# A change to a kernel

A Trainium2 kernel in raw Bass. Each change is traced through the code before it is run; then its result is given, and at the end why.

## The inputs

From the reference program:

~~~python
D_MODEL = 1024
BATCH = 1
SEQ = 1024
DEPTH = 1
DEC_BATCH = 1
DEC_SEQ = 64
PAST_LEN = 1024
CHUNK = 64
NORM_EPS = 1e-6
LOG_FLOOR = 1e-30
HG_HEADS = 4
HG_DK = 128
HG_DV = 128
HG_KW = HG_HEADS * HG_DK
HG_W = HG_HEADS * HG_DV
GLA_HEADS = 4
GLA_DK = 64
GLA_DV = 128
GLA_KW = GLA_HEADS * GLA_DK
GLA_W = GLA_HEADS * GLA_DV
GLA_GATE_RANK = 16
GLA_GATE_NORM = 16.0
IN_SPLITS = (HG_KW, HG_KW, HG_W, HG_W, GLA_KW, GLA_KW, GLA_W, GLA_W, GLA_GATE_RANK, D_MODEL, D_MODEL)
IN_COLS = sum(IN_SPLITS)
N_GROUPS = 4
EXPERTS_PER_GROUP = 8
N_EXPERTS = N_GROUPS * EXPERTS_PER_GROUP
TOPK_IN_GROUP = 2
D_EXPERT = 512
MOE_BLOCK = 128
kernel_name = 'hybrid_hgrn2_gla_hmoe_stream_step'
_drawn_inputs = setup_inputs
def setup_inputs(seed: int = 0) -> dict:
    key = jax.random.key(seed)
    ks = jax.random.split(key, 32)
    f32 = jnp.float32
    def nrm(k, shape, scale):
        return jax.random.normal(k, shape, f32) * scale
    D = D_MODEL
    return {
        'x_prompt': nrm(ks[0], (BATCH, SEQ, D), 1.0),
        'x_sample': nrm(ks[1], (DEC_BATCH, DEC_SEQ, D), 1.0),
        'c_prompt': nrm(ks[2], (BATCH, D), 1.0),
        'c_sample': nrm(ks[3], (DEC_BATCH, D), 1.0),
        'state_hgrn': nrm(ks[4], (DEPTH, DEC_BATCH, HG_HEADS, HG_DK, HG_DV), 0.5),
        'state_gla': nrm(ks[5], (DEPTH, DEC_BATCH, GLA_HEADS, GLA_DK, GLA_DV), 2.0),
        'w_ada': nrm(ks[6], (DEPTH, D, 6 * D), 0.5 * D ** -0.5),
        'b_ada': nrm(ks[7], (DEPTH, 6 * D), 0.02),
        'norm_mix': 1.0 + nrm(ks[8], (DEPTH, D), 0.02),
        'norm_ffn': 1.0 + nrm(ks[9], (DEPTH, D), 0.02),
        'w_in': nrm(ks[10], (DEPTH, D, IN_COLS), D ** -0.5),
        'hg_lb': nrm(ks[11], (DEPTH, HG_KW), 0.5),
        'hg_onorm': 1.0 + nrm(ks[12], (DEPTH, HG_DV), 0.02),
        'w_gk2': nrm(ks[13], (DEPTH, GLA_GATE_RANK, GLA_KW), GLA_GATE_RANK ** -0.5),
        'b_gk': nrm(ks[14], (DEPTH, GLA_KW), 0.1),
        'gla_onorm': 1.0 + nrm(ks[15], (DEPTH, GLA_DV), 0.02),
        'w_br_a': nrm(ks[16], (DEPTH, HG_W, D), HG_W ** -0.5),
        'w_br_b': nrm(ks[17], (DEPTH, GLA_W, D), GLA_W ** -0.5),
        'w_out': nrm(ks[18], (DEPTH, D, D), D ** -0.5),
        'w_rg': nrm(ks[19], (DEPTH, D, N_GROUPS), D ** -0.5),
        'b_rg': nrm(ks[20], (DEPTH, N_GROUPS), 0.01),
        'w_re': nrm(ks[21], (DEPTH, D, N_EXPERTS), D ** -0.5),
        'b_re': nrm(ks[22], (DEPTH, N_EXPERTS), 0.01),
        'w_e_gate': nrm(ks[23], (DEPTH, N_EXPERTS, D, D_EXPERT), D ** -0.5),
        'w_e_up': nrm(ks[24], (DEPTH, N_EXPERTS, D, D_EXPERT), D ** -0.5),
        'w_e_down': nrm(ks[25], (DEPTH, N_EXPERTS, D_EXPERT, D), D_EXPERT ** -0.5),
        'norm_final': 1.0 + nrm(ks[26], (D,), 0.02),
    }
def setup_inputs(seed=0):
    import zlib
    import numpy as np
    out = dict(_drawn_inputs(seed))
    spreads = {}
    factors = {'state_hgrn': 8.0,
     'norm_ffn': 5.388,
     'hg_onorm': 8.0,
     'gla_onorm': 8.0,
     'b_rg': 8.0,
     'b_re': 8.0,
     'norm_final': 2.776}
    for name, (base, spread) in spreads.items():
        noise = np.random.default_rng([zlib.crc32(name.encode()), seed]).standard_normal(out[name].shape)
        drawn = base * np.exp(spread * noise) if base else spread * noise
        out[name] = __import__('jax').numpy.asarray(drawn.astype(out[name].dtype))
    for name, factor in factors.items():
        out[name] = (out[name] * factor).astype(out[name].dtype)
    return out
~~~

## The kernel

This version passes the check below. Parts that the changes do not touch are left out, as marked.

~~~python
from contextlib import ExitStack
import numpy as np
import concourse.bass as bass
from concourse import mybir
F32 = mybir.dt.float32
F32R = mybir.dt.float32r
BF16 = mybir.dt.bfloat16
I32 = mybir.dt.int32
U32 = mybir.dt.uint32
ALU = mybir.AluOpType
ACT = mybir.ActivationFunctionType
AX = mybir.AxisListType
P = 128
D = 1024
KD = D // P
T_PROMPT = 1024
T_SAMPLE = 64
T = T_PROMPT + T_SAMPLE
# ... lines 19 to 39 left out
def hold(eng, stage):
    eng.sem_inc(stage.held, 1)
# ... lines 42 to 44 left out
class Stage:
# ... lines 46 to 52 left out
    def sb(self, name, shape, dtype=F32, side="left"):
        self.starts[name] = -(-self.nc.sbuf_base // 32) * 32
        return self.ctx.enter_context(self.nc.sbuf_tensor(f"{self.name}_{name}", shape, dtype, side=side))
    def over(self, name, other, start, shape, dtype=F32):
        return self.nc.alloc_sbuf_tensor_at(f"{self.name}_{name}", shape, dtype, offset=self.starts[other] + start)
    def psum(self, name, shape, dtype=F32):
        return self.ctx.enter_context(self.nc.psum_tensor(f"{self.name}_psum_{name}", shape, dtype))
    def sem(self, name):
        s = self.nc.alloc_semaphore(f"{self.name}_{name}")
        self.sems.append(s)
        return s
    def soft_sem(self, name):
        s = self.nc.alloc_semaphore(f"{self.name}_{name}")
        self.soft.append(s)
        return s
# ... lines 68 to 74 left out
def raise_to_start(sp, stage):
    for s in stage.sems:
# ... lines 77 to 81 left out
def condition(nc, a, mod_d, h_hi, h_lo, ident):
# ... lines 83 to 85 left out
    with Stage(nc, "c") as s:
# ... lines 87 to 111 left out
        w_in = [s.sem(f"w_in{i}") for i in range(4)]
        x_in = [s.sem(f"x_in{i}") for i in range(4)]
# ... lines 114 to 117 left out
        x_normed, x_turned, h_full, hi_done, lo_done = (
            s.sem("x_normed"), s.sem("x_turned"), s.sem("h_full"), s.sem("hi_done"), s.sem("lo_done"))
# ... lines 120 to 126 left out
        def _(sp):
# ... lines 128 to 130 left out
            for j in range(NA):
                if j >= 4:
                    reach(sp, ada_done, j - 3)
                sp.dma_start(w[:, j % 4], w_ada[:, :, j * AC:(j + 1) * AC]).then_inc(w_in[j % 4], 16)
                for t in {1: (0,), 2: (1,), 3: (2,)}.get(j, (j - 1,) if 4 <= j <= NT + 1 else ()):
                    src, n = rows_of(t)
                    if t >= 4:
                        reach(sp, x_normed, t - 3)
                    sp.dma_start(x[0:n, t % 4, :], src).then_inc(x_in[t % 4], 16)
# ... lines 140 to 145 left out
        def _(pool):
# ... lines 147 to 152 left out
            for t in range(NT + 1):
                t0, n = TILES[t]
                reach(pool, h_full, t + 1)
                nc.gpsimd.tensor_copy(h_hi[:, :, t0:t0 + n], hf[:, t % 2, :, 0:n]).then_inc(hi_done, 1)
        @block.scalar
        def _(act):
# ... lines 159 to 172 left out
            def normalise(t):
                src, n = rows_of(t)
# ... lines 175 to 205 left out
        def _(dve):
            dve.wait_ge(c_act, 3)
            nc.vector.scalar_tensor_tensor(out=c_sig[:, :], in0=c_rows[:, :], scalar=0.0, in1=c_tmp[:, :],
                                           op0=ALU.min, op1=ALU.subtract).then_inc(c_dve, 1)
# ... lines 210 to 234 left out
            def low_half(t):
                t0, n = TILES[t]
                reach(dve, hi_done, t + 1)
                nc.vector.tensor_tensor(h_lo[:, :, t0:t0 + n], hf[:, t % 2, :, 0:n],
                                        h_hi[:, :, t0:t0 + n].bitcast(F32), ALU.subtract).then_inc(lo_done, 1)
# ... lines 240 to 291 left out
def mixers(nc, a, h, h_hi, h_lo, m_hi, m_lo, merged, ident, mix_d, gate_d, outs, consts, ahead):
# ... lines 293 to 339 left out
    with Stage(nc, "x") as s:
        ones, mean, filled_in = s.sb("ones", [P, P]), s.sb("mean", [P, P]), s.sem("filled_in")
        w = s.sb("w", [P, 2, KD, P])
        w_hi, w_lo = s.sb("w_hi", [P, 2, KD, P], F32R), s.sb("w_lo", [P, 2, KD, P], F32R)
# ... lines 344 to 363 left out
        w_in = [s.sem(f"w_in{i}") for i in range(2)]
# ... lines 365 to 397 left out
        def _(sp):
# ... lines 399 to 401 left out
            for n, (u, name) in enumerate(loads):
# ... lines 403 to 405 left out
                sp.dma_start(w[:, n % 2], w_cols[:, :, col:col + P]).then_inc(w_in[n % 2], 16)
            def branch_weights(i):
                n = len(loads) + i
                sp.wait_ge(w_lo_done, n - 1)
                for half in range(2):
                    sp.dma_start(w[:, n % 2, half * NB:(half + 1) * NB], w_branch[half][:, :, i * P:(i + 1) * P]).then_inc(w_in[n % 2], 16)
            def gate_rows(i):
                for half in range(2):
                    sp.dma_start(gates[i][half][:, :], gate_d[i + half * KD]).then_inc(gate_in[i % 2], 16)
# ... lines 415 to 430 left out
            for i in range(3, KD):
# ... lines 432 to 438 left out
                if i >= 4:
                    sp.dma_start(ahead["w"][:, i - 4, :], w_out[:, i - 4, :]).then_inc(ahead["w_in"][i - 4], 16)
        @block.gpsimd
        def _(pool):
# ... lines 443 to 447 left out
            nc.gpsimd.tensor_tensor(lr_lo[:, :, :], lr_w[:, :, :], lr_hi[:, :, :].bitcast(F32), ALU.subtract).then_inc(lr_split, 1)
            for n in range(len(loads)):
# ... lines 450 to 452 left out
                nc.gpsimd.tensor_copy(w_hi[:, n % 2], w[:, n % 2]).then_inc(w_hi_done, 1)
            def branch_high(i):
                n = len(loads) + i
                pool.wait_ge(w_in[n % 2], 16 * (len(loads) // 2 + 2 * (i // 2 + 1)))
# ... lines 457 to 460 left out
                nc.gpsimd.tensor_copy(w_hi[:, n % 2], w[:, n % 2]).then_inc(w_hi_done, 1)
# ... lines 462 to 630 left out
        def _(act):
            nc.scalar.preload_act_table_set("natural_log_exp_and_others")
            def keep(u, name, c):
# ... lines 634 to 649 left out
                elif name == "q" and not HG[u]:
                    nc.scalar.activation(dst[:, c0:c0 + n], p_proj[:, e % 2, 0:n], ACT.Copy, scale=float(GLA_DK) ** -0.5).then_inc(proj_kept, 1)
                else:
                    nc.scalar.activation(dst[:, c0:c0 + n], p_proj[:, e % 2, 0:n], ACT.Copy).then_inc(proj_kept, 1)
            def xi_of(u, name):
                return G0[u] + int(name[1])
            def log_one_plus_part(part, src, dst, sem, n0):
                if part == 0:
                    nc.scalar.activation(dst[:, :], src[:, :], ACT.Abs).then_inc(sem, 1)
# ... lines 659 to 664 left out
            def log_one_plus(src, dst, sem, n0):
                for part in range(3):
                    log_one_plus_part(part, src, dst, sem, n0)
# ... lines 668 to 686 left out
            def ends(u):
# ... lines 688 to 693 left out
                nc.scalar.activation(eb_last[:, u % 2, NT:NT + 1], b[:, T - 1:T], ACT.Exp).then_inc(eb_done, 1)
# ... lines 695 to 724 left out
            def keep_output(u, j):
# ... lines 726 to 728 left out
                nc.scalar.activation(v[sub][:, t0:t0 + n], p_o[:, j % 2, 0:n], ACT.Copy).then_inc(o_kept, 1)
            def keep_tok(u, i):
# ... lines 731 to 733 left out
                nc.scalar.activation(tok[0:n, i % 2, 0:1 + SUB[u], :], p_tok[0:n, 0:(1 + SUB[u]) * P].rearrange("p (a c) -> p a c", c=P),
                                     ACT.Copy).then_inc(tok_kept, 1)
# ... lines 736 to 757 left out
            for c, (c0, n) in enumerate(COLS):
                reach(act, lr_done, c + 1)
                nc.scalar.activation(lr[:, c0:c0 + n], p_tok[0:RANK, 0:n], ACT.Copy).then_inc(lr_kept, 1)
# ... lines 761 to 894 left out
            for c, (c0, n) in enumerate(COLS):
                act.wait_ge(last_ready, c + 1)
                nc.scalar.activation(h_hi[:, LAST, c0:c0 + n], v[0][:, c0:c0 + n], ACT.Copy).then_inc(last_hi, 1)
            gate_x_out(u, NX[u] - 1)
            states_out(u)
            for i in range(KD):
                for c, (c0, n) in enumerate(COLS):
                    if i + 1 == KD:
                        act.wait_ge(piece_done, i * NC + c + 1)
                        nc.scalar.activation(m_hi[:, i, c0:c0 + n], merged[:, i, c0:c0 + n], ACT.Copy).then_inc(m_hi_done, 1)
                if i + 1 < KD:
                    act.wait_ge(piece_done, (i + 1) * NC)
                    nc.scalar.activation(m_hi[:, i, :], merged[:, i, :], ACT.Copy).then_inc(m_hi_done, 1)
            reach(act, state_out, 16 * (2 * NU))
        @block.vector
        def _(dve):
            V = nc.vector
            def decay_log(u):
                reach(dve, z_act, 3 * u + 3)
                V.scalar_tensor_tensor(out=t1[:, :], in0=(k[u % 2] if HG[u] else b)[:, :], scalar=0.0, in1=t1[:, :],
                                       op0=ALU.min, op1=ALU.subtract).then_inc(z_dve, 1)
            def decay_bound(u):
                kk = k[u % 2]
                reach(dve, z_dve, 3 * u + 1)
                if HG[u]:
                    V.tensor_tensor(kk[:, :], t1[:, :], kk[:, :], ALU.subtract).then_inc(z_dve, 1)
# ... lines 921 to 930 left out
            def level_diff(u, l):
# ... lines 932 to 935 left out
                V.tensor_tensor(ll[:, :, 0, :], r, bb[:, :, 0, :], ALU.subtract).then_inc(lev_diff, 1)
                V.tensor_tensor(ll[:, :, 1, :], bb[:, :, 1, :], r, ALU.subtract).then_inc(lev_diff, 1)
            def ends_diff(u):
                for c0, n, m in ((0, P, NT), (T_PROMPT, T_SAMPLE, 1)):
                    bb = b[:, c0:c0 + n * m].rearrange("p (m n) -> p m n", n=n)
                    V.tensor_tensor(ke[:, c0:c0 + n * m].rearrange("p (m n) -> p m n", n=n),
                                    bb[:, :, n - 1:n].broadcast_to([P, m, n]), bb, ALU.subtract).then_inc(ke_diff, 1)
            def query_low(u):
                reach(dve, q_act, 4 * N_HG[u] + 3)
                V.scalar_tensor_tensor(out=qe[:, :], in0=q[:, :], scalar=0.0, in1=qe[:, :],
                                       op0=ALU.min, op1=ALU.subtract).then_inc(q_dve, 1)
# ... lines 947 to 965 left out
            def gate_x(u, n_):
                xi = G0[u] + n_
                reach(dve, x_act, 4 * xi + 3)
                V.scalar_tensor_tensor(out=x[xi % 2][:, :], in0=x[xi % 2][:, :], scalar=0.0, in1=tg[:, :],
                                       op0=ALU.min, op1=ALU.subtract).then_inc(x_dve, 1)
            def gate_g(u, sub):
                reach(dve, g_act, 4 * (H0[u] + sub) + 3)
                V.scalar_tensor_tensor(out=tg[:, :], in0=g[sub][:, :], scalar=0.0, in1=tg[:, :],
                                       op0=ALU.min, op1=ALU.subtract).then_inc(g_dve, 1)
# ... lines 975 to 1011 left out
            def next_low():
# ... lines 1013 to 1017 left out
                V.tensor_tensor(w_lo[:, n % 2], w[:, n % 2], w_hi[:, n % 2].bitcast(F32), ALU.subtract).then_inc(w_lo_done, 1)
                low_no += 1
            def mix_low(n):
                row = MIX_ROWS[n]
                dve.wait_ge(mix_hi_done, n + 1)
                V.tensor_tensor(h_lo[:, row, :], land[:, row, :], h_hi[:, row, :].bitcast(F32), ALU.subtract).then_inc(mix_lo_done, 1)
# ... lines 1024 to 1034 left out
            def last_low(c):
                c0, n = COLS[c]
                dve.wait_ge(last_hi, c + 1)
                V.tensor_tensor(h_lo[:, LAST, c0:c0 + n], v[0][:, c0:c0 + n], h_hi[:, LAST, c0:c0 + n].bitcast(F32),
                                ALU.subtract).then_inc(last_lo, 1)
# ... lines 1040 to 1050 left out
            def merged_low(i, c0, n):
                dve.wait_ge(m_hi_done, i + 1 if n == T else i + 1 + [x for x, _ in COLS].index(c0))
                V.tensor_tensor(m_lo[:, i, c0:c0 + n], merged[:, i, c0:c0 + n], m_hi[:, i, c0:c0 + n].bitcast(F32),
                                ALU.subtract).then_inc(m_lo_done, 1)
# ... lines 1055 to 1151 left out
            for i in range(KD):
# ... lines 1153 to 1155 left out
                if i:
                    merged_low(i - 1, 0, T)
# ... lines 1158 to 1171 left out
def out_router(nc, a, mod_d, x2_d, h2_d, m_hi, m_lo, ident, consts, route, early, ahead):
    NTT = NT + 1
    eid, pos, wts, m_all = route["eid"], route["pos"], route["wts"], route["m_all"]
    with Stage(nc, "o") as s:
        w = ahead["w"]
        w_hi, w_lo = s.sb("w_hi", [P, KD, D], F32R), s.sb("w_lo", [P, KD, D], F32R)
        rows = s.sb("rows", [P, 2, 3, D])
        x, x2, h2 = s.sb("x", [P, 2, D]), s.sb("x2", [P, 2, D]), s.sb("h2", [P, 2, D])
        hT = s.sb("hT", [P, KD, P])
        stat = s.sb("stat", [P, 2, 8])
        w_r, b_r = s.sb("w_r", [P, KD, 36]), s.sb("b_r", [P, 36])
# ... lines 1183 to 1188 stand in the diff
        at_ready, table_done, tri_in = s.sem("at_ready"), s.sem("table_done"), s.sem("tri_in")
        w_in = ahead["w_in"]
        x_in, x2_out, h2_out = ([s.sem(f"{name}{i}") for i in range(2)] for name in ("x_in", "x2_out", "h2_out"))
        w_hi_done, w_lo_done = s.sem("w_hi_done"), s.sem("w_lo_done")
        rows_in, rows_scaled, small_in, ready = s.sem("rows_in"), s.sem("rows_scaled"), s.sem("small_in"), s.sem("ready")
        m_done, m_gated, x2_ready, sumsq, rstd_act, rstd_dve = (
            s.sem("m_done"), s.sem("m_gated"), s.sem("x2_ready"), s.sem("sumsq"), s.sem("rstd_act"), s.sem("rstd_dve"))
# ... lines 1196 to 1220 left out
        def _(sp):
            sp.dma_start(h2[:, 0, 0:P], a["shapes"][:, NMASK + P + 4 * (NT + 1):]).then_inc(tri_in, 16)
            ROW_ORDER, PARTS = [(g, i) for g in range(2) for i in range(3)], (2, 4, 3)
            def mod_rows(g, i):
                sp.dma_start(rows[:, g, i, :], mod_d[g:g + 1, PARTS[i] * D:(PARTS[i] + 1) * D].partition_broadcast(P)).then_inc(rows_in, 16)
            for g, i in ROW_ORDER[:2]:
                mod_rows(g, i)
            for k in range(4, KD):
                reach(sp, w_lo_done, k - 3)
                sp.dma_start(w[:, k % 4, :], w_out[:, k, :]).then_inc(w_in[k % 4], 16)
# ... lines 1231 to 1237 left out
            def store(t):
                t0, n = TILES[t]
                reach(sp, x2_ready, t + 1)
                sp.dma_start(x2_d[t0:t0 + n, :], x2[0:n, t % 2, :]).then_inc(x2_out[t % 2], 16)
                reach(sp, h2_ready, t + 1)
                sp.dma_start(h2_d[t0:t0 + n, :], h2[0:n, t % 2, :]).then_inc(h2_out[t % 2], 16)
            for t in range(NTT):
                src, n = x_rows(t)
                if t >= 2:
                    reach(sp, x2_ready, t - 1)
                sp.dma_start(x[0:n, t % 2, :], src).then_inc(x_in[t % 2], 16)
                if t >= 1:
                    store(t - 1)
            def weights(i):
                part, e, half = weight_order()[i]
                sp.dma_start(weight_rows(early["w"][i], part), weight_view(a, part, e, half)).then_inc(early["w_in"][i], 16)
            reach(sp, m_done, NTT)
# ... lines 1255 to 1257 left out
            for i in range(2, RING):
                weights(i)
            for i in range(2):
                reach(sp, x2_out[i], 16 * ((NTT + 1 - i) // 2))
                reach(sp, h2_out[i], 16 * ((NTT + 1 - i) // 2))
        @block.gpsimd
        def _(pool):
            nc.gpsimd.memset(m_before[:, :], 0.0).then_inc(ready, 1)
            nc.gpsimd.memset(ones_b[:, :], 1.0).then_inc(ready, 1)
            pool.wait_ge(tri_in, 16)
            nc.gpsimd.tensor_copy(tri_b[:, :], h2[:, 0, 0:P]).then_inc(ready, 1)
# ... lines 1269 to 1274 stand in the diff
                reach(act, w_in[k % 4], 16 * (k // 4 + 1))
                nc.scalar.activation(w_hi[:, k, :], w[:, k % 4, :], ACT.Copy).then_inc(w_hi_done, 1)
            def statistic(t):
                n = TILES[t][1]
                q = stat[0:n, t % 2]
                reach(act, x2_ready, t + 1)
                if t == 0:
                    act.wait_ge(ready, 6)
                if t >= 2:
                    reach(act, h2_ready, t - 1)
                    reach(act, h2_turned, t - 1)
                    reach(act, h2_out[t % 2], 16 * (t // 2))
                nc.scalar.activation(h2[0:n, t % 2, :], x2[0:n, t % 2, :], ACT.Square, scale=float(D) ** -0.5,
# ... lines 1288 to 1292 left out
            def keep_turned(t):
# ... lines 1294 to 1297 left out
                nc.scalar.activation(hT[:, :, 0:n], p_h[:, :, 0:n], ACT.Copy).then_inc(hT_ready, 1)
# ... lines 1299 to 1301 left out
                nc.scalar.activation(gap[:, ta:tb], gap[:, ta:tb], ACT.Exp).then_inc(gap_exp, 1)
                reach(act, diff_ready, b + 1)
                nc.scalar.activation(ratio[:, ta:tb], second[:, ta:tb], ACT.Exp).then_inc(ratio_ready, 1)
            for t in range(NTT):
                statistic(t)
# ... lines 1307 to 1313 stand in the diff
            steps = 0
            def step(ins):
                nonlocal steps
                ins.then_inc(routed, 1)
                steps += 1
                reach(dve, routed, steps)
            def residual(t):
                n, g = TILES[t][1], int(t == NT)
                reach(dve, m_done, t + 1)
# ... lines 1323 to 1326 left out
                reach(dve, x_in[t % 2], 16 * (t // 2 + 1))
                V.tensor_tensor(x2[0:n, t % 2, :], x2[0:n, t % 2, :], x[0:n, t % 2, :], ALU.add).then_inc(x2_ready, 1)
# ... lines 1329 to 1412 left out
            for k in range(KD):
                reach(dve, w_hi_done, k + 1)
                V.tensor_tensor(w_lo[:, k, :], w[:, k % 4, :], w_hi[:, k, :].bitcast(F32), ALU.subtract).then_inc(w_lo_done, 1)
# ... lines 1416 to 1443 left out
            step(V.memset(m_tile[TILES[NT][1]:P, NT, :], 0.0))
            count_tiles(m_all[:, :], NTT)
            add_table(1)
            step(V.scalar_tensor_tensor(out=tsum[:, 0, :], in0=tsum[:, 0, :], scalar=64.0, in1=tsum[:, 1, :],
# ... lines 1448 to 1454 stand in the diff
                t0, n = TILES[t]
                c = 512 * half
                if t >= 2 and half == 0:
                    reach(pe, m_gated, t - 1)
                for k in range(KD):
                    m = split_matmul(nc, p_m[0:n, t % 2, c:c + 512], (m_hi[:, k, t0:t0 + n], m_lo[:, k, t0:t0 + n]),
                                     (w_hi[:, k, c:c + 512], w_lo[:, k, c:c + 512]), k == 0, k == KD - 1)
                if half:
                    m.then_inc(m_done, 1)
# ... lines 1464 to 1510 left out
            m.then_inc(m_done, 1)
# ... lines 1512 to 1532 left out
F = 512
CAP = 128
RING = 8
NOVER = 2 * T // (CAP + 1)
NSLOT = NE * CAP + NOVER * P
EMPTY = 8192
SLOTS_AT = 18
def weight_order():
# ... lines 1541 to 1543 left out
    return [(part, e, half) for part, e in order + [("d", NE - 1)] for half in range(2)]
def half_rows(part, half):
    n = KD // 2 if part != "d" else F // P // 2
    return slice(half * n, (half + 1) * n)
def weight_view(a, part, e, half):
    name = {"g": "w_e_gate", "u": "w_e_up", "d": "w_e_down"}[part]
    return a[name][0][e].rearrange("(k p) f -> p k f", p=P)[:, half_rows(part, half), :]
def weight_rows(ap, part):
    return ap.rearrange("p (k f) -> p k f", k=KD // 2 if part != "d" else F // P // 2)
def experts(nc, a, mod_d, x2_d, outs, consts, route, table_d, h2_d, y_d, ident, early):
    N, KF, HALF = CAP, F // P, 512
    order = weight_order()
    place = {m: i for i, m in enumerate(order)}
    with Stage(nc, "e") as s:
        w, w_in = early["w"], early["w_in"]
# ... lines 1559 to 1566 stand in the diff
        p_x, p_y = s.psum("x", [P, KD, N]), s.psum("y", [P, D])
        p_g, p_u, p_h = s.psum("g", [P, F]), s.psum("u", [P, F]), s.psum("h", [P, KF, N])
        p_c = s.psum("c", [P, 512])
        NTT = NT + 1
        NK = 2 * NTT
        eid, pos = (route[x][:, :, :].rearrange("p t k -> p (t k)") for x in ("eid", "pos"))
# ... lines 1573 to 1576 left out
        hot = s.sb("hot", [P, NK, NE])
        first, base, slot, over = (s.sb(x, [P, NK]) for x in ("first", "base", "slot", "over"))
        dest = s.sb("dest", [P, NK], I32)
        before, owner = s.sb("before", [1, NOVER, NE]), s.sb("owner", [1, NOVER])
        whole = NSLOT // P * P
# ... lines 1582 to 1590 stand in the diff
        h_turned, h_hi_done, h_lo_done, y_kept = s.sem("h_turned"), s.sem("h_hi_done"), s.sem("h_lo_done"), s.sem("y_kept")
        listed, combined = s.sem("listed"), s.sem("combined")
        views = (a["w_e_gate"][0].rearrange("e (k p) f -> p e k f", p=P),
                 a["w_e_up"][0].rearrange("e (k p) f -> p e k f", p=P),
                 a["w_e_down"][0].rearrange("e (k p) d -> p e k d", p=P))
        FIRST, COUNT = NE * CAP, NOVER
        v = Stage(nc, "v")
        v_wg, v_wu = s.over("v_wg", "g_hi", 0, [P, KD, F]), s.over("v_wu", "g_lo", 0, [P, KD, F])
        v_wd = s.over("v_wd", "u_hi", 0, [P, KF, D])
        v_x, v_xT = s.over("v_x", "u_lo", 0, [N, D]), s.over("v_xT", "u_lo", 4 * D, [P, KD, N])
        v_act, v_y = s.over("v_act", "u_lo", 8 * D, [P, KF * N]), s.over("v_y", "u_lo", 12 * D, [N, D])
        v_tbl, v_src = s.sb("v_tbl", [N, COUNT], I32), s.sb("v_src", [N, COUNT], I32)
        v_gi, v_yi, v_load = s.sb("v_gi", [N, 1], I32), s.sb("v_yi", [N, 1], I32), s.sb("v_load", [1, 2], I32)
        v_w_in = [v.sem(f"{m}_in") for m in "gud"]
        v_tbl_in, v_src_ready, v_cleared = v.sem("tbl_in"), v.sem("src_ready"), v.sem("cleared")
        v_x_in, v_y_out = v.soft_sem("x_in"), v.soft_sem("y_out")
# ... lines 1607 to 1613 left out
        g2, nf, x3 = early["g2"], early["nf"], early["x2"]
        ys = s.over("ys", "g_hi", 0, [P, NTT, 2, D])
        y1, junk = s.over("y1", "d_lo", 0, [P, 3, D]), s.over("junk", "d_lo", 12 * D, [P, D])
        ALONE = 2
        diag, diag_last = s.over("diag", "xg", 0, [P, NT, 2, P]), s.sb("diag_last", [P, 2, P])
# ... lines 1619 to 1621 left out
        wts = route["wts"]
# ... lines 1623 to 1637 left out
        def _(sp):
            for i, (part, e, half) in enumerate(order):
# ... lines 1640 to 1643 left out
                sp.dma_start(staged(part, e, half), weight_view(a, part, e, half)).then_inc(w_in[i % RING], 16)
            for part, t in (("g", 0), ("u", NT // 2)):
                sp.wait_ge(lo_done[part], 2 * NE)
                sp.dma_start(early["x2_rows"][:, t:t + NT // 2, :],
                             x2_d[t * P:(t + NT // 2) * P, :].rearrange("(t p) d -> p t d", p=P)).then_inc(x2_in, 16)
            sp.wait_ge(lo_done["d"], 2 * NE - 2)
            sp.dma_start(x3[NT][0:T_SAMPLE], x2_d[T_PROMPT:T, :]).then_inc(x2_in, 16)
            for g in range(2):
                sp.dma_start(g2[:, g, :], mod_d[g:g + 1, 5 * D:6 * D].partition_broadcast(P)).then_inc(rows_in, 16)
            sp.dma_start(nf, a["norm_final"].rearrange("(o d) -> o d", o=1).partition_broadcast(P)).then_inc(rows_in, 16)
            n = number(sp)
            with sp.If(n > 0):
# ... lines 1656 to 1658 left out
                sp.dma_start(v_tbl[:, :], table_d[FIRST:FIRST + N * COUNT, :].rearrange("(e p) o -> p (e o)", p=N),
                             allow_slow_non_contiguous=True).then_inc(v_tbl_in, 16)
                with sp.Fori(0, n) as e:
                    who = sp.value_load(route["owner"][0:1, bass.ds(e, 1)], min_val=0, max_val=NE - 1)
                    for dst, view, sem, free in zip((v_wg, v_wu, v_wd), views, v_w_in, (v_g_done, v_u_done, v_y_done)):
                        sp.wait_ge(free, after(e))
                        hold(sp, v)
                        sp.dma_start(dst[:, :, :], view[:, bass.ds(who, 1)].rearrange("p e k f -> p (e k) f")).then_inc(sem, 16)
# ... lines 1667 to 1677 left out
        def _(pool):
            def gather(e):
                if e >= 2:
                    reach(pool, x_turned, e - 1)
                nc.gpsimd.indirect_dma_start(out=xg[:, e % 2, :], out_offset=None, in_=h2_d,
                                             in_offset=bass.IndirectOffsetOnAxis(ap=src[:, e:e + 1], axis=0),
                                             bounds_check=T - 1, oob_is_err=False).then_inc(x_in[e % 2], 16)
            def scatter(e):
                reach(pool, y_kept, e + 1)
                nc.gpsimd.indirect_dma_start(out=y_d, out_offset=bass.IndirectOffsetOnAxis(ap=tbl[:, e:e + 1], axis=0),
                                             in_=y[:, e % 2, :], in_offset=None,
                                             bounds_check=2 * T - 1, oob_is_err=False).then_inc(y_out[e % 2], 16)
            def spare(t):
                n = TILES[t][1]
                for k in range(2):
# ... lines 1693 to 1703 stand in the diff
            pool.dma_start(table_d[0:whole, :].rearrange("(p c) o -> p (c o)", p=P), empty[:, 0:whole // P]).then_inc(emptied, 16)
            if whole < NSLOT:
                pool.dma_start(table_d[whole:NSLOT, :].rearrange("(p c) o -> p (c o)", c=1), empty[0:NSLOT - whole, 0:1]).then_inc(emptied, 16)
            for e in range(NE):
                if e + 2 < NE:
                    gather(e + 2)
# ... lines 1710 to 1725 left out
            with pool.If(n > 0):
# ... lines 1727 to 1733 left out
                with pool.Fori(0, n) as e:
                    pool.wait_ge(v_x_in, arrived(e))
                    hold(pool, v)
                    nc.gpsimd.tensor_copy(v_gi[:, :], v_src[:, bass.ds(e, 1)]).then_inc(v_gi_ready, 1)
# ... lines 1738 to 1740 left out
                    nc.gpsimd.indirect_dma_start(out=v_x[:, :], out_offset=None, in_=h2_d,
                                                 in_offset=bass.IndirectOffsetOnAxis(ap=v_gi[:, 0:1], axis=0),
                                                 bounds_check=T - 1, oob_is_err=False).then_inc(v_x_in, 16)
                    pool.wait_ge(v_y_out, arrived(e))
                    hold(pool, v)
                    nc.gpsimd.tensor_copy(v_yi[:, :], v_tbl[:, bass.ds(e, 1)]).then_inc(v_yi_ready, 1)
# ... lines 1747 to 1749 left out
                    nc.gpsimd.indirect_dma_start(out=y_d, out_offset=bass.IndirectOffsetOnAxis(ap=v_yi[:, 0:1], axis=0),
                                                 in_=v_y[:, :], in_offset=None,
                                                 bounds_check=2 * T - 1, oob_is_err=False).then_inc(v_y_out, 16)
                pool.wait_ge(v_y_out, arrived(n))
            pool.wait_ge(tabled, NK * 16)
            for b in range(2):
                pool.wait_ge(y_out[b], arrived(NE // 2 - 1))
            pool.sem_inc(combined, 1)
        @block.scalar
        def _(act):
            nc.scalar.preload_act_table_set("natural_log_exp_and_others")
            def high(part, e, halves=(0, 1)):
                for half in halves:
                    i = place[part, e, half]
                    reach(act, w_in[i % RING], 16 * (i // RING + 1))
                    if e and half == 0:
                        reach(act, used[part], e)
                    nc.scalar.activation(his[part][:, half_rows(part, half), :], staged(part, e, half), ACT.Copy).then_inc(hi_done[part], 1)
            def x_high(e):
                reach(act, x_turned, e + 1)
                nc.scalar.activation(x_hi[:, :, :], p_x[:, :, :], ACT.Copy).then_inc(x_hi_done, 1)
            def silu(e):
                reach(act, g_done, e + 1)
                nc.scalar.activation(hid[:, :], p_g[0:N, :], ACT.Abs).then_inc(silu_act, 1)
# ... lines 1774 to 1777 left out
                if e + 1 < NE:
                    high("g", e + 1, (0,))
                reach(act, silu_dve, 2 * e + 1)
                nc.scalar.activation(hid[:, :], hid[:, :], ACT.Exp).then_inc(silu_act, 1)
            def hidden_high(e):
                reach(act, h_turned, e + 1)
                nc.scalar.activation(hid_hi[:, :, :], p_h[:, :, :], ACT.Copy).then_inc(h_hi_done, 1)
            def keep_y(e):
                reach(act, d_done, e + 1)
# ... lines 1787 to 1793 stand in the diff
                silu(e)
                if e + 1 < NE:
                    high("g", e + 1, (1,))
                    x_high(e + 1)
                    high("u", e + 1)
# ... lines 1799 to 1801 left out
                high("d", e)
            keep_y(NE - 1)
            n = number(act)
            with act.If(n > 0):
                with act.Fori(0, n) as e:
                    act.wait_ge(v_turned, after(e + 1))
                    act.wait_ge(v_u_done, after(e))
                    nc.scalar.activation(v_xT[:, :, :], p_x[:, :, :], ACT.Copy).then_inc(v_xT_ready, 1)
# ... lines 1810 to 1820 left out
                    nc.scalar.activation(v_y[:, :], p_y[0:N, :], ACT.Copy).then_inc(v_y_kept, 1)
            def scale_y(t):
                n = TILES[t][1]
                act.wait_ge(y_in[t], 16)
                nc.scalar.activation(y1[0:n, t % 3, :], ys[0:n, t, 0, :], ACT.Copy, scale=wts[0:n, t, 0:1]).then_inc(y_scaled, 1)
            def square(t):
# ... lines 1827 to 1830 left out
                nc.scalar.activation(junk[0:n, :], x3[t][0:n], ACT.Square, scale=float(D) ** -0.5,
# ... lines 1832 to 1847 left out
        def _(dve):
            V = nc.vector
            steps = 0
            def step(ins):
                nonlocal steps
# ... lines 1853 to 1859 stand in the diff
                return x.unsqueeze(2).broadcast_to([P, NK, NE])
            def bookkeeping(e):
                if e == 1:
                    dve.wait_ge(counted, 1)
                    dve.wait_ge(filled, 2)
                    step(V.tensor_copy(cnt[:, :], p_c[:, 0:NE]))
                    step(V.tensor_scalar(extra[:, :], cnt[:, :], float(CAP), None, ALU.is_gt))
                if 2 <= e < 2 + (T - CAP - 1) // P:
                    step(V.scalar_tensor_tensor(out=extra[:, :], in0=cnt[:, :], scalar=float(CAP + (e - 1) * P), in1=extra[:, :],
                                                op0=ALU.is_gt, op1=ALU.add))
                if e == 10:
                    step(V.tensor_tensor_scan(incl[:, :], ones[:, :], extra[:, :], 0.0, ALU.mult, ALU.add))
                    step(V.tensor_tensor(excl[:, :], incl[:, :], extra[:, :], ALU.subtract))
# ... lines 1873 to 1878 left out
                if e == 14:
                    step(V.scalar_tensor_tensor(out=base[:, :], in0=eid, scalar=float(CAP), in1=pos, op0=ALU.mult, op1=ALU.add))
                    step(V.scalar_tensor_tensor(out=slot[:, :], in0=first[:, :], scalar=float(P), in1=pos, op0=ALU.mult, op1=ALU.add))
                if e == 15:
                    step(V.scalar_tensor_tensor(out=slot[:, :], in0=slot[:, :], scalar=float(NE * CAP - CAP), in1=base[:, :],
                                                op0=ALU.add, op1=ALU.subtract))
                    step(V.tensor_scalar(over[:, :], pos, float(CAP), None, ALU.is_ge))
                if e == 16:
                    step(V.tensor_tensor(slot[:, :], slot[:, :], over[:, :], ALU.mult))
# ... lines 1888 to 1895 left out
                if e == SLOTS_AT + 2:
                    step(V.tensor_scalar(owner[:, :], owner[:, :], float(NE - 1), None, ALU.min))
                    step(V.tensor_copy(route["owner"][0:1, 0:NOVER], owner[:, :]))
                    V.tensor_copy(route["n_extra"][0:1, 0:1], incl[0:1, NE - 1:NE]).then_inc(listed, 1)
            def low(part, e, halves=(0, 1)):
                for half in halves:
                    rows = half_rows(part, half)
                    reach(dve, hi_done[part], 2 * e + half + 1)
                    V.tensor_tensor(los[part][:, rows, :], staged(part, e, half), his[part][:, rows, :].bitcast(F32),
                                    ALU.subtract).then_inc(lo_done[part], 1)
            def x_low(e):
                reach(dve, x_hi_done, e + 1)
                V.tensor_tensor(x_lo[:, :, :], p_x[:, :, :], x_hi[:, :, :].bitcast(F32), ALU.subtract).then_inc(x_lo_done, 1)
            def hidden(e):
                reach(dve, silu_act, 4 * e + 3)
                V.scalar_tensor_tensor(out=hid[:, :], in0=p_g[0:N, :], scalar=0.0, in1=hid[:, :],
                                       op0=ALU.min, op1=ALU.subtract).then_inc(silu_dve, 1)
                if e + 1 < NE:
                    low("g", e + 1, (0,))
                reach(dve, silu_act, 4 * e + 4)
                V.tensor_tensor(hid[:, :], hid[:, :], p_g[0:N, :], ALU.mult).then_inc(silu_dve, 1)
                reach(dve, silu_dve, 2 * e + 2)
                reach(dve, u_done, e + 1)
                V.tensor_tensor(hid[:, :], hid[:, :], p_u[0:N, :], ALU.mult).then_inc(hid_done, 1)
# ... lines 1920 to 1926 stand in the diff
                hidden(e)
                if e + 1 < NE:
                    low("g", e + 1, (1,))
                    x_low(e + 1)
                    low("u", e + 1)
                hidden_low(e)
                low("d", e)
                bookkeeping(e)
            n = number(dve)
            with dve.If(n > 0):
                dve.wait_ge(v_tbl_in, landed(1))
                V.tensor_scalar(v_src[:, :], v_tbl[:, :], 1, None, ALU.logical_shift_right).then_inc(v_src_ready, 1)
                with dve.Fori(0, n) as e:
                    dve.wait_ge(v_silu_act, after(e * 4 + 3))
                    V.scalar_tensor_tensor(out=v_act[:, :], in0=p_g[:, :], scalar=0.0, in1=v_act[:, :],
                                           op0=ALU.min, op1=ALU.subtract).then_inc(v_silu_dve, 1)
# ... lines 1943 to 1984 left out
        def _(pe):
            def turn_x(e):
                pe.wait_ge(x_in[e % 2], arrived(e // 2))
                if e:
                    reach(pe, x_lo_done, e)
                for k in range(KD):
                    m = nc.tensor.transpose(p_x[:, k, :], xg[:, e % 2, k * P:(k + 1) * P], ident[0:N, 0:N])
                m.then_inc(x_turned, 1)
            def gate_up(e):
                reach(pe, x_lo_done, e + 1)
                for part, p, done in (("g", p_g, g_done), ("u", p_u, u_done)):
                    if e:
                        reach(pe, hid_done, e)
                    for k in range(KD):
                        if k % (KD // 2) == 0:
                            reach(pe, lo_done[part], 2 * e + k // (KD // 2) + 1)
                        m = split_matmul(nc, p[0:N, :], (x_hi[:, k, :], x_lo[:, k, :]),
                                         (his[part][:, k, :], los[part][:, k, :]), k == 0, k == KD - 1)
                    m.then_inc(done, 1)
            def turn_hidden(e):
# ... lines 2005 to 2007 left out
                for f in range(KF):
                    m = nc.tensor.transpose(p_h[:, f, :], hid[:, f * P:(f + 1) * P], ident[0:N, 0:N])
                m.then_inc(h_turned, 1)
            def down(e):
# ... lines 2012 to 2014 left out
                for c in range(0, D, HALF):
                    for f in range(KF):
                        if c == 0 and f % (KF // 2) == 0:
                            reach(pe, lo_done["d"], 2 * e + f // (KF // 2) + 1)
# ... lines 2019 to 2028 stand in the diff
                    turn_x(e + 1)
                if e:
                    down(e - 1)
                turn_hidden(e)
            down(NE - 1)
            n = number(pe)
            with pe.If(n > 0):
                pe.wait_ge(v_cleared, after(1))
                pe.wait_ge(y_kept, NE)
                with pe.Fori(0, n) as e:
# ... lines 2039 to 2041 left out
                    for k in range(KD):
                        m = nc.tensor.transpose(p_x[:, k, :], v_x[:, k * P:(k + 1) * P], ident[0:N, 0:N])
                    m.then_inc(v_turned, 1)
                    pe.wait_ge(v_xT_ready, after(e + 1))
                    for w_, p, into, done in ((v_wg, p_g, v_w_in[0], v_g_done), (v_wu, p_u, v_w_in[1], v_u_done)):
                        pe.wait_ge(into, landed(e + 1))
                        pe.wait_ge(v_hid_ready, after(e))
                        for f in range(KF):
                            for k in range(KD):
                                m = nc.tensor.matmul(p[:, f * N:(f + 1) * N], w_[:, k, f * P:(f + 1) * P], v_xT[:, k, :],
# ... lines 2052 to 2057 left out
                    for c in range(0, D, 512):
                        for f in range(KF):
                            m = nc.tensor.matmul(p_y[0:N, c:c + 512], v_act[:, f * N:(f + 1) * N], v_wd[:, f, c:c + 512],
                                                 start=(f == 0), stop=(f == KF - 1))
# ... lines 2062 to 2087 left out
def program(nc, a, outs, scratch):
    with Stage(nc, "all") as s:
# ... lines 2090 to 2097 left out
        NTT = NT + 1
        route = {"eid": s.sb("eid", [P, NTT, 2]), "pos": s.sb("pos", [P, NTT, 2]), "wts": s.sb("wts", [P, NTT, 2]),
                 "m_all": s.sb("m_all", [P, NE], BF16), "tbl": s.sb("tbl", [P, NE], I32), "src": s.sb("src", [P, NE], I32),
# ... lines 2101 to 2113 left out
        m_hi = nc.alloc_sbuf_tensor_at("mg_hi", [P, KD, T], F32R, offset=MERGED_AT)
        m_lo = nc.alloc_sbuf_tensor_at("mg_lo", [P, KD, T], F32R, offset=MERGED_AT + 4 * KD * T)
        merged = nc.alloc_sbuf_tensor_at("mg_sum", [P, KD, T], F32, offset=MERGED_AT + 4 * KD * T)
        assert nc.sbuf_top == MERGED_AT + 8 * KD * T
        wo = Stage(nc, "wo")
        ahead = {"w": nc.alloc_sbuf_tensor_at("wo_ring", [P, 4, D], F32, offset=MERGED_AT - 16 * D),
                 "w_in": [wo.sem(f"w_in{i}") for i in range(4)]}
        with Stage(nc, "h") as h:
            h_hi = h.sb("hi", [P, KD, T], F32R)
            h_lo = h.sb("lo", [P, KD, T], F32R)
            condition(nc, a, scratch["mod"], h_hi, h_lo, ident)
            rows = {kind: tuple(x.rearrange("l b h k v -> (l b h k) v") for x in o)
                    for kind, o in (("hg", (outs[2], outs[4])), ("gla", (outs[3], outs[5])))}
            mixers(nc, a, h, h_hi, h_lo, m_hi, m_lo, merged, ident, scratch["mix"], scratch["gate"], rows, consts,
                   ahead)
# ... lines 2129 to 2135 stand in the diff
                wo.sb("fence", [P, 4 * D], side="right")
                out_router(nc, a, scratch["mod"], scratch["x2"], scratch["h2"], m_hi, m_lo, ident, consts, route, early, ahead)
                wo.clear()
            x2_rows = m.over("x2", "hi", 0, [P, NT, D])
            rest = m.over("rows", "lo", 0, [P, 4, D])
            early.update(x2=[x2_rows[:, t, :] for t in range(NT)] + [rest[:, 0, :]], x2_rows=x2_rows, g2=rest[:, 1:3, :], nf=rest[:, 3, :])
            experts(nc, a, scratch["mod"], scratch["x2"], outs, consts, route, scratch["table"], scratch["h2"], scratch["y"], ident, early)
            m.clear()
OUTPUTS = [(1, T_PROMPT, D), (1, T_SAMPLE, D), (1, 1, HG_HEADS, HG_DK, DV), (1, 1, GLA_HEADS, GLA_DK, DV),
           (1, 1, HG_HEADS, HG_DK, DV), (1, 1, GLA_HEADS, GLA_DK, DV)]
SCRATCH = {"mod": ((2, 6 * D), F32), "mix": ((8, P, T), F32), "gate": ((16, P, T), F32), "x2": ((T, D), F32), "h2": ((T, D), F32),
           "y": ((2 * T, D), F32), "table": ((NSLOT, 1), I32)}
def kernel(**inputs):
# ... lines 2149 to 2157 left out
    scratch = {n: nc.dram_tensor(f"scratch_{n}", shape, dtype).ap() for n, (shape, dtype) in SCRATCH.items()}
# ... lines 2159 to 2161 left out
~~~

## The check

Each version is built for the chip and then run in the instruction-level simulator with its race detector on. The run must end, and the outputs must be finite and agree with the reference within bounds. A version can fail by a data race, a semaphore race, a deadlock, NaN or inf, wrong values, a read of memory that it has not written, or a refusal by the build. The simulator fills memory that was never written with NaN and refuses most reads of bytes that still belong to an earlier tile. The race detector takes semaphore waits and drains, with what follows from them, as order. Queue order serves between TensorE's matmuls and transposes, except in the row-tile case below; on another engine it does not order a compute instruction's write after an earlier compute instruction's read, whatever the distance. It also counts as data races, when nothing orders them, two engines on one PSUM bank and 32-partition quadrant, reads included; two matmuls from different row tiles of one tiling mode into one bank and quadrant; and two Pool instructions in which different Q7 cores both read or both write the same 16 partitions, the cores being counted from each operand's start partition. A wait on an engine's compute instruction covers its earlier compute instructions. Most reads of SBUF or PSUM bytes last written under another tensor's name are refused, padding included.

## Change 1, to the kernel above

~~~diff
--- before.py
+++ after.py
@@ -1183,6 +1183,10 @@
         m_tile, m_before = s.sb("m_tile", [P, NTT, NE], BF16), s.sb("m_before", [P, NE], BF16)
         tri_b, ones_b = s.sb("tri_b", [P, P], BF16), s.sb("ones_b", [P, P], BF16)
         p_m, p_h = s.psum("m", [P, 2, D]), s.psum("h", [P, KD, P])
+        g_hi, g_lo = s.over("g_hi", "w_hi", 0, [P, KD, F], F32R), s.over("g_lo", "w_hi", 4 * KD * F, [P, KD, F], F32R)
+        xg, tokens_at = s.over("xg", "x", 0, [CAP, 2, D]), s.starts["x"]
+        src_ready, cleared = s.sem("src_ready"), s.sem("cleared")
+        early["at"] = {"g_hi": s.starts["w_hi"], "g_lo": s.starts["w_hi"] + 4 * KD * F, "xg": tokens_at}
         at, digits = s.sb("at", [P, 2, 2, P], BF16), s.sb("digits", [P, 2, 2, 2, NE], BF16)
         BATCHES = [(0, 6), (6, NTT)]
         p_l, p_r = s.psum("l", [P, 512]), s.psum("r", [P, 512])
@@ -1269,6 +1273,16 @@
             nc.gpsimd.memset(m_all[:, :], 0.0).then_inc(ready, 1)
             nc.gpsimd.memset(eid[:, :, :], 0.0).then_inc(ready, 1)
             nc.gpsimd.memset(pos[:, :, :], 0.0).then_inc(ready, 1)
+            pool.wait_ge(x2_ready, NTT)
+            nc.gpsimd.memset(xg[:, :, :], 0.0).then_inc(cleared, 1)
+            pool.wait_ge(cleared, 1)
+            for i in range(2):
+                pool.wait_ge(h2_out[i], 16 * ((NTT + 1 - i) // 2))
+            pool.wait_ge(src_ready, 1)
+            for e in range(2):
+                nc.gpsimd.indirect_dma_start(out=xg[:, e, :], out_offset=None, in_=h2_d,
+                                             in_offset=bass.IndirectOffsetOnAxis(ap=route["src"][:, e:e + 1], axis=0),
+                                             bounds_check=T - 1, oob_is_err=False).then_inc(early["x_in"][e], 16)
         @block.scalar
         def _(act):
             for k in range(KD):
@@ -1307,7 +1321,14 @@
                 keep_turned(t)
                 if t == BATCHES[0][1]:
                     soft(0)
+            def first_high(half):
+                act.wait_ge(early["w_in"][half], 16)
+                act.wait_ge(m_done, NTT)
+                nc.scalar.activation(g_hi[:, half_rows("g", half), :], weight_rows(early["w"][half], "g"),
+                                     ACT.Copy).then_inc(early["g_hi_done"], 1)
+            first_high(0)
             soft(1)
+            first_high(1)
         @block.vector
         def _(dve):
             V = nc.vector
@@ -1448,7 +1469,11 @@
                                         op0=ALU.mult, op1=ALU.add))
             step(V.tensor_scalar(tsum[:, 1, :], tsum[:, 0, :], -1.0, float(EMPTY), ALU.mult, ALU.add))
             step(V.tensor_copy(route["tbl"][:, :], tsum[:, 1, :]))
-            step(V.tensor_scalar(route["src"][:, :], route["tbl"][:, :], 1, None, ALU.logical_shift_right))
+            V.tensor_scalar(route["src"][:, :], route["tbl"][:, :], 1, None, ALU.logical_shift_right).then_inc(src_ready, 1)
+            for half in range(2):
+                dve.wait_ge(early["g_hi_done"], half + 1)
+                V.tensor_tensor(g_lo[:, half_rows("g", half), :], weight_rows(early["w"][half], "g"),
+                                g_hi[:, half_rows("g", half), :].bitcast(F32), ALU.subtract).then_inc(early["g_lo_done"], 1)
         @block.tensor
         def _(pe):
             def project(t, half):
@@ -1559,8 +1584,10 @@
         tbl, src = route["tbl"], route["src"]
         g_hi, g_lo = s.sb("g_hi", [P, KD, F], F32R), s.sb("g_lo", [P, KD, F], F32R)
         u_hi, u_lo = s.sb("u_hi", [P, KD, F], F32R), s.sb("u_lo", [P, KD, F], F32R)
-        d_hi, d_lo = s.sb("d_hi", [P, KF, D], F32R), s.sb("d_lo", [P, KF, D], F32R)
-        xg, y = s.sb("xg", [N, 2, D]), s.sb("y", [N, 2, D])
+        d_hi = s.sb("d_hi", [P, KF, D], F32R)
+        y, xg = s.sb("y", [N, 2, D]), s.sb("xg", [N, 2, D])
+        d_lo = s.sb("d_lo", [P, KF, D], F32R)
+        assert all(s.starts[name] == start for name, start in early["at"].items())
         x_hi, x_lo = s.sb("x_hi", [P, KD, N], F32R), s.sb("x_lo", [P, KD, N], F32R)
         hid = s.sb("hid", [N, F])
         hid_hi, hid_lo = s.sb("hid_hi", [P, KF, N], F32R), s.sb("hid_lo", [P, KF, N], F32R)
@@ -1582,9 +1609,9 @@
         filled, counted, placed, slots_ready, emptied, tabled, valued = (
             s.sem("filled"), s.sem("counted"), s.sem("placed"), s.sem("slots_ready"), s.soft_sem("emptied"), s.soft_sem("tabled"),
             s.sem("valued"))
-        cleared = s.sem("cleared")
-        x_in, y_out = ([s.soft_sem(f"{x}{i}") for i in range(2)] for x in ("x_in", "y_out"))
-        hi_done, lo_done = ({m: s.sem(f"{m}_{x}_done") for m in "gud"} for x in ("hi", "lo"))
+        x_in, y_out = early["x_in"], [s.soft_sem(f"y_out{i}") for i in range(2)]
+        hi_done, lo_done = ({m: s.sem(f"{m}_{x}_done") for m in "ud"} for x in ("hi", "lo"))
+        hi_done["g"], lo_done["g"] = early["g_hi_done"], early["g_lo_done"]
         x_turned, x_hi_done, x_lo_done = s.sem("x_turned"), s.sem("x_hi_done"), s.sem("x_lo_done")
         g_done, u_done, d_done = s.sem("g_done"), s.sem("u_done"), s.sem("d_done")
         silu_act, silu_dve, hid_done = s.sem("silu_act"), s.sem("silu_dve"), s.sem("hid_done")
@@ -1693,11 +1720,6 @@
                     nc.gpsimd.indirect_dma_start(out=table_d, out_offset=bass.IndirectOffsetOnAxis(ap=dest[0:n, 2 * t + k:2 * t + k + 1], axis=0),
                                                  in_=value[0:n, t, k:k + 1], in_offset=None,
                                                  bounds_check=NSLOT - 1, oob_is_err=False).then_inc(tabled, 16)
-            pool.wait_ge(cleared, 1)
-            gather(0)
-            nc.gpsimd.memset(xg[:, 1, :], 0.0).then_inc(cleared, 1)
-            pool.wait_ge(cleared, 2)
-            gather(1)
             nc.gpsimd.memset(empty[:, :], EMPTY).then_inc(valued, 1)
             nc.gpsimd.iota(value[:, :, :], pattern=[[2 * P, NTT], [1, 2]], base=0, channel_multiplier=2).then_inc(valued, 1)
             pool.wait_ge(valued, 2)
@@ -1787,7 +1809,6 @@
                 if e >= 2:
                     act.wait_ge(y_out[e % 2], arrived(e // 2 - 1))
                 nc.scalar.activation(y[:, e % 2, :], p_y[0:N, :], ACT.Copy).then_inc(y_kept, 1)
-            high("g", 0)
             x_high(0)
             high("u", 0)
             for e in range(NE):
@@ -1853,7 +1874,6 @@
                 ins.then_inc(placed, 1)
                 steps += 1
                 reach(dve, placed, steps)
-            V.memset(xg[:, 0, :], 0.0).then_inc(cleared, 1)
             V.memset(ones_b[:, :], 1.0).then_inc(filled, 1)
             V.memset(ones[:, :], 1.0).then_inc(filled, 1)
             def experts_of(x):
@@ -1920,7 +1940,6 @@
             def hidden_low(e):
                 reach(dve, h_hi_done, e + 1)
                 V.tensor_tensor(hid_lo[:, :, :], p_h[:, :, :], hid_hi[:, :, :].bitcast(F32), ALU.subtract).then_inc(h_lo_done, 1)
-            low("g", 0)
             x_low(0)
             low("u", 0)
             for e in range(NE):
@@ -2019,10 +2038,9 @@
                         m = split_matmul(nc, p_y[0:N, c:c + HALF], (hid_hi[:, f, :], hid_lo[:, f, :]),
                                          (d_hi[:, f, c:c + HALF], d_lo[:, f, c:c + HALF]), f == 0, f == KF - 1)
                 m.then_inc(d_done, 1)
+            turn_x(0)
             pe.wait_ge(filled, 2)
             nc.tensor.matmul(p_c[:, 0:NE], ones_b[:, :], route["m_all"][:, :], start=True, stop=True).then_inc(counted, 1)
-            pe.wait_ge(cleared, 2)
-            turn_x(0)
             for e in range(NE):
                 gate_up(e)
                 if e + 1 < NE:
@@ -2129,7 +2147,8 @@
         with Stage(nc, "mg") as m:
             m.starts.update(hi=MERGED_AT, lo=MERGED_AT + 4 * KD * T)
             m.sb("fence", [P, 2 * KD * T], side="right")
-            early = {"stage": m, "w_in": [m.sem(f"w_in{i}") for i in range(RING)],
+            early = {"stage": m, "w_in": [m.sem(f"w_in{i}") for i in range(RING)], "x_in": [m.sem(f"x_in{i}") for i in range(2)],
+                     "g_hi_done": m.sem("g_hi_done"), "g_lo_done": m.sem("g_lo_done"),
                      "w": [ring[:, i, :] for ring in [m.over(f"ring_{x}", x, 0, [P, RING // 2, 2048]) for x in ("hi", "lo")]
                            for i in range(RING // 2)]}
             with wo:
~~~

### Trace

1. Hunks in order.
- 1183: stage `o` gains `g_hi`, `g_lo` laid over `w_hi`, `xg` over `x`, semaphores `src_ready` and `cleared`, and `early["at"]`.
- 1269: Pool clears `xg` and gathers tokens for experts 0 and 1.
- 1307: ACT makes `g_hi` around `soft(1)`.
- 1448: DVE signals `src_ready` and makes `g_lo`.
- 1559: `d_lo`, `y`, `xg` are reordered in stage `e`, with an address assert.
- 1582: `x_in`, `hi_done["g"]`, `lo_done["g"]` come from `early`; `cleared` goes.
- 1693, 1787, 1853, 1920: the old gathers, `high("g", 0)`, the memsets and `low("g", 0)` go.
- 2019: `turn_x(0)` moves ahead of the count matmul.
- 2129: stage `mg` owns the new semaphores.

2. Does the assert hold? In `o`, `w_hi` takes 8*1024*4 = 32768 bytes, `w_lo` 32768, `rows` 2*3*1024*4 = 24576. So `x` starts 90112 after `w_hi`. In `e`, `g_hi`, `g_lo`, `u_hi`, `u_lo`, `d_hi` take 16384 each, 81920, and `y` takes 8192, so `xg` starts at 90112. `g_lo` is at 16384 = 4*KD*F in both. All sizes are multiples of 32, and both stages open under the same left-hand allocations as printed. The assert holds.

3. May ACT overwrite `w_hi` with `g_hi`? The readers of `w_hi` are DVE (making `w_lo`) and the PE projections. ACT has `act.wait_ge(m_done, NTT)`, with NTT = 9. `m.then_inc(m_done, 1)` follows each tile's second half, so nine means every projection is over, and those waited on the low halves made by DVE. `g_lo` spans bytes 16384 to 32767 of `w_hi`, still inside it. DVE writes it after `g_hi_done` reaches half+1, hence after `m_done`. Ordered.

4. Are the ring halves there? `act.wait_ge(early["w_in"][half], 16)` covers slots 0 and 1. SP issues them in lines left out (1255 to 1257), after `reach(sp, m_done, NTT)`. DVE reads the same slot through `g_hi_done`, which follows ACT's wait. Half 0 has rows 0 to 3, half 1 rows 4 to 7. The subtract has SBUF operands only, all 128 partitions, so its inputs share a start quadrant.

5. May Pool clear `xg` over `x`? `x` is written by SP's loads and read by the DVE add which increments `x2_ready`. `pool.wait_ge(x2_ready, NTT)` waits for the ninth; each add waited on its load. The memset is followed by `cleared >= 1`. For h2, `h2_out[0]` must reach 80 (tiles 0, 2, 4, 6, 8) and `h2_out[1]` 64 (tiles 1, 3, 5, 7), so all DRAM rows have landed. `src_ready` orders the offsets. The index is EMPTY shifted, 4096, for an empty place, above T-1, so the row stays zero. No race and no NaN here.

6. Does the changed order block an engine? DVE's last step on `src` now increments only `src_ready`. Then it waits for `g_hi_done` 1 and 2. ACT's `first_high(0)` needs only weights and `m_done`. `soft(1)` needs DVE work placed before these waits. `first_high(1)` follows. SP's weights need nothing from the new instructions in the printed lines. No cycle shows.

7. Do the semaphore counts still agree in `e`? `g_hi_done` and `g_lo_done` are 2 each after `o`. Expert 0 needs `reach(pe, lo_done["g"], 1)` then 2; expert 1's `high` brings `hi_done` to 3 and 4, and `low("g", 1)` waits for 2*1+half+1, 3 and 4. The last expert, 31, ends at 64 = 2*NE. `x_in[0]` gets one gather in `o` for expert 0 and then expert 2 and so on. `arrived` and the soft kind's clearing are in left-out lines, so the change from `soft_sem` to `sem` cannot be settled. `cleared` in `e` has no printed user left: its two waits and three clears are removed together.

8. Who wrote the bytes that `e` reads, and under what name? `over` calls `alloc_sbuf_tensor_at(f"{self.name}_{name}", ...)`, so the gathers in stage `o` write the tensor `o_xg`. Stage `e` creates a separate tensor by `s.sb("xg", [N, 2, D])`, named `e_xg`. The removed lines were the only writes under `e_xg` for experts 0 and 1: both memsets, `gather(0)` and `gather(1)`. Next on PE comes `turn_x(0)`, with `nc.tensor.transpose(p_x[:, k, :], xg[:, e % 2, ...], ...)`. Its `xg` is `e_xg`, and its bytes were last written as `o_xg`. The check refuses most reads of bytes last written under another tensor's name.

9. Could `xg` in `e` be rebound to the old tensor? The printed allocation line makes a new one, and `early` carries `"at"` with plain numbers only, not tensor handles. The ring `early["w"]` and `ahead["w"]`, by contrast, are passed as handles and keep their name. The assert compares addresses, which says nothing of names. The question stays open only against the unseen line that defines `his`, and that does not concern `xg`.

10. Does the same hold for the weights? ACT wrote `o_g_hi` and DVE `o_g_lo`. With `high("g", 0)` and `low("g", 0)` gone, `gate_up(0)` reads `his["g"][:, k, :]` and `los["g"][:, k, :]`. Those maps are in left-out lines; `g_hi` and `g_lo` in that stage are `e_g_hi` and `e_g_lo`, so a second refused read would follow.

11. Later overlays: `diag` over `xg` is NT*2*P*4 = 8192 bytes and fits. `y1` over `d_lo` takes 12288 and `junk` 4096 at 12288, ending at 16384. Both fit after the move.

12. Weighing: addresses, order and counts agree in every place that can be traced. The remaining fault is met on every schedule: the first transpose of `turn_x(0)` reads under `e_xg` what was written under `o_xg`. It comes before the matmuls on the weights. The forecast is a refused read of another tensor's data. The remaining doubt is over the unseen semaphore classes and how the name rule treats equal addresses.

Verdict before the run: it reads memory that it has not written, or goes out of bounds (chance of passing: 12 in 100).

### Result

The version read memory that it had not written, or went out of bounds.

~~~text
RuntimeError: Attempt to read data for sbuf tensor e_g_hi (id: 98) accessed memory that's potentially conflicting with
  - o_g_hi_10215 (line 57, 
~~~

## Trying a fix

Steps 8 and 10 found it. The message, cut after "line 57,", names `e_g_hi` (id: 98) as read and `o_g_hi_10215` as the conflict. The repair here hands on the written handles; `e_g_lo` and `e_xg` carry the same slip of name, so all three are mended.

~~~diff
--- before.py
+++ after.py
@@ -1188,4 +1188,5 @@
         src_ready, cleared = s.sem("src_ready"), s.sem("cleared")
         early["at"] = {"g_hi": s.starts["w_hi"], "g_lo": s.starts["w_hi"] + 4 * KD * F, "xg": tokens_at}
+        early.update(g_hi=g_hi, g_lo=g_lo, xg=xg)
         at, digits = s.sb("at", [P, 2, 2, P], BF16), s.sb("digits", [P, 2, 2, 2, NE], BF16)
         BATCHES = [(0, 6), (6, NTT)]
@@ -1589,4 +1590,5 @@
         d_lo = s.sb("d_lo", [P, KF, D], F32R)
         assert all(s.starts[name] == start for name, start in early["at"].items())
+        g_hi, g_lo, xg = early["g_hi"], early["g_lo"], early["xg"]
         x_hi, x_lo = s.sb("x_hi", [P, KD, N], F32R), s.sb("x_lo", [P, KD, N], F32R)
         hid = s.sb("hid", [N, F])
~~~

Stage `e` now reads and rewrites the three buffers under the names that stage `o` wrote. Its own allocations still reserve the space and supply `starts`, as the fences do for `wo_ring` and `m_ring`, so no total changes. The maps behind `his` and `los` likely follow the rebinding. A semaphore fault from moving `x_in` out of the soft kind could still be hidden, which keeps the chance moderate to good. Chance of passing: 73 in 100.

The patched version passed the check.

The run confirms that the renamed access satisfies the check; it was not run on a chip. The patch only quiets the check: addresses, instructions and waits stay, and nothing is given up. No other place shows the slip. "and supply `starts`, as the fences do" is false: `m.starts.update(...)` gives `hi` and `lo`, and its rings are `mg_ring_hi` and `mg_ring_lo`, since `over` puts the stage's name "mg" in front. The order of `his` and `los` was a guess at left-out lines.

## Why change 1 failed

The deciding rule is in the check's text: for most reads, the name under which bytes were last written must be the name under which they are read. Before the change, `high("g", 0)`, `low("g", 0)` and the clears and gathers in stage `e` wrote under that stage's own names.

The assert already held the addresses equal, and the printed waits order writers before readers. A chip should thus read the right bytes, so only the checker objects.

The trace in hindsight. The forecast was right. Steps 8 and 10 decided it.

Step 12 is false in "the first transpose of `turn_x(0)` reads under `e_xg`" as the fault met first: by PE order that transpose precedes `gate_up(0)`, yet the message reports `e_g_hi`. Nothing printed explains this.

Step 7 is false in "its two waits and three clears": the diff removes three waits (Pool for 1 and 2, PE for 2) and two clearing memsets.

Step 2's equal left-hand allocations and step 10's `his` and `los` rested on left-out lines. The patched version's pass, with the assert and the `early` semaphores kept, settles the addresses and step 7's soft-semaphore doubt for the simulator. As `xg` was rebound in the same patch, no run tested its mismatch alone.

To carry over. When a change moves the first writes of a buffer into an earlier stage through an overlay at the same address, check that each later read names the tensor under which its bytes were last written, by the handed-on handle or after a fresh write; an assert on equal addresses does not satisfy a checker that goes by name.
